# A change to a kernel

A Trainium2 kernel in raw Bass. Each change is traced through the code before it is run; then its result is given, and at the end why.

## The inputs

From the reference program:

~~~python
D_MODEL = 1024
BATCH = 1
SEQ = 1024
DEPTH = 1
DEC_BATCH = 1
DEC_SEQ = 64
PAST_LEN = 256
CHUNK = 64
HEAD_DIM = 64
N_FOX_HEADS = 8
N_SWA_HEADS = 8
N_SWA_KV = 2
SWA_GROUP = N_SWA_HEADS // N_SWA_KV
WINDOW = 128
WIN_CHUNKS = WINDOW // CHUNK
Q_BLOCK = 128
FOX_W = N_FOX_HEADS * HEAD_DIM
SWA_QW = N_SWA_HEADS * HEAD_DIM
SWA_KVW = N_SWA_KV * HEAD_DIM
MIX_W = FOX_W + SWA_QW
PROJ_W = 3 * FOX_W + N_FOX_HEADS + SWA_QW + 2 * SWA_KVW
N_GROUPS = 4
EXPERTS_PER_GROUP = 8
N_EXPERTS = N_GROUPS * EXPERTS_PER_GROUP
TOP_K = 2
D_EXPERT = 128
FORGET_BIAS = 4.0
EPS = 1e-6
SCALE = HEAD_DIM ** -0.5
F32 = jnp.float32
kernel_name = 'hybrid_fox_swa_hmoe_stream_step'
_drawn_inputs = setup_inputs
def setup_inputs(seed: int = 0) -> dict:
    key = jax.random.key(seed)
    ks = jax.random.split(key, 24)
    nrm = jax.random.normal
    L = DEPTH
    return {
        'x_prompt': nrm(ks[0], (BATCH, SEQ, D_MODEL), F32),
        'x_sample': nrm(ks[1], (DEC_BATCH, DEC_SEQ, D_MODEL), F32),
        'cache_fox_k': nrm(ks[2], (L, DEC_BATCH, PAST_LEN, N_FOX_HEADS, HEAD_DIM), F32),
        'cache_fox_v': nrm(ks[3], (L, DEC_BATCH, PAST_LEN, N_FOX_HEADS, HEAD_DIM), F32),
        'cache_fox_logf': jax.nn.log_sigmoid(FORGET_BIAS + nrm(ks[4], (L, DEC_BATCH, PAST_LEN, N_FOX_HEADS), F32)),
        'cache_swa_k': nrm(ks[5], (L, DEC_BATCH, WINDOW, N_SWA_KV, HEAD_DIM), F32),
        'cache_swa_v': nrm(ks[6], (L, DEC_BATCH, WINDOW, N_SWA_KV, HEAD_DIM), F32),
        'g_mix_norm': 1.0 + 0.02 * nrm(ks[7], (L, D_MODEL), F32),
        'w_in': nrm(ks[8], (L, D_MODEL, PROJ_W), F32) * D_MODEL ** -0.5,
        'b_forget': FORGET_BIAS + 0.1 * nrm(ks[9], (L, N_FOX_HEADS), F32),
        'swa_sinks': 0.5 * nrm(ks[10], (L, N_SWA_HEADS), F32),
        'g_fox_out': 1.0 + 0.02 * nrm(ks[11], (L, FOX_W), F32),
        'g_swa_out': 1.0 + 0.02 * nrm(ks[12], (L, SWA_QW), F32),
        'w_out': nrm(ks[13], (L, MIX_W, D_MODEL), F32) * MIX_W ** -0.5,
        'g_ffn_norm': 1.0 + 0.02 * nrm(ks[14], (L, D_MODEL), F32),
        'w_router_group': nrm(ks[15], (L, D_MODEL, N_GROUPS), F32) * D_MODEL ** -0.5,
        'b_router_group': 0.01 * nrm(ks[16], (L, N_GROUPS), F32),
        'w_router_expert': nrm(ks[17], (L, D_MODEL, N_EXPERTS), F32) * D_MODEL ** -0.5,
        'b_router_expert': 0.01 * nrm(ks[18], (L, N_EXPERTS), F32),
        'w_gate': nrm(ks[19], (L, N_EXPERTS, D_MODEL, D_EXPERT), F32) * D_MODEL ** -0.5,
        'w_up': nrm(ks[20], (L, N_EXPERTS, D_MODEL, D_EXPERT), F32) * D_MODEL ** -0.5,
        'w_down': nrm(ks[21], (L, N_EXPERTS, D_EXPERT, D_MODEL), F32) * D_EXPERT ** -0.5,
        'g_final': 1.0 + 0.02 * nrm(ks[22], (D_MODEL,), F32),
    }
def setup_inputs(seed=0):
    import zlib
    import numpy as np
    out = dict(_drawn_inputs(seed))
    spreads = {}
    factors = {'g_fox_out': 2.974,
     'b_router_group': 24.112,
     'b_router_expert': 5.239,
     'g_final': 7.943,
     'g_swa_out': 6.109,
     'g_ffn_norm': 4.204}
    for name, (base, spread) in spreads.items():
        noise = np.random.default_rng([zlib.crc32(name.encode()), seed]).standard_normal(out[name].shape)
        drawn = base * np.exp(spread * noise) if base else spread * noise
        out[name] = jnp.asarray(drawn.astype(out[name].dtype))
    for name, factor in factors.items():
        out[name] = (out[name] * factor).astype(out[name].dtype)
    return out
~~~

## The kernel

This version passes the check below. Parts that the changes do not touch are left out, as marked.

~~~python
from contextlib import ExitStack
import concourse.bass as bass
import numpy as np
from concourse import mybir
F32 = mybir.dt.float32
F32R = mybir.dt.float32r
BF16 = mybir.dt.bfloat16
I32 = mybir.dt.int32
ALU = mybir.AluOpType
ACT = mybir.ActivationFunctionType
AX = mybir.AxisListType
P = 128
D = 1024
C = D // P
SEQ, DEC, PAST, WIN = 1024, 64, 256, 128
NP_T = SEQ // P
NT = NP_T + 1
SAMPLE = NP_T
NK = NT + PAST // P
DH = 64
NH = 8
QKV = 3 * NH * DH
SWA = NH * DH + 2 * 2 * DH
PROJ = QKV + NH + SWA
GRP, EPG = 4, 8
NE = GRP * EPG
FE = 128
NOVER = 2 * NT * P // P - 2
NTILES = NE + NOVER
TOK = NT * P
SCALE = DH ** -0.5
EPS = 1e-6
# ... lines 33 to 39 stand in the diff
def build(nc, t):
    ctx = ExitStack()
    with ctx:
        def sb(name, shape, dt=F32):
            return ctx.enter_context(nc.sbuf_tensor(name, shape, dt))
        def sem(name):
            return ctx.enter_context(nc.semaphore(name))
        ds = bass.ds
        def sb_at(name, shape):
            at_ = -(-nc.sbuf_base // 32) * 32
            return sb(name, shape), at_
        def rounded(name, base, first, *shape):
            n_ = int(np.prod(shape))
            r = nc.alloc_sbuf_tensor_at(name, [P, n_], F32R, offset=base + 4 * first)
            return r[:, :] if len(shape) == 1 else r[:, :].rearrange("p (a b) -> p a b", b=shape[1])
        def cut(region, at, *shape):
            n = int(np.prod(shape))
            ap = region[:, at:at + n]
            if len(shape) == 2:
                ap = ap.rearrange("p (a b) -> p a b", b=shape[1])
            return ap
        big, big_at = sb_at("big", [P, C * PROJ])
        xh = rounded("xh", big_at, 0, NT * C, P)
        xl = rounded("xl", big_at, NT * D, NT * C, P)
        wf_raw, wf_lo = cut(big, 2 * NT * D, C, NH), rounded("wf_lo", big_at, 2 * NT * D, C, NH)
        assert 2 * NT * D + C * NH <= C * PROJ
        o_all = big[:, 0:NT * D].rearrange("p (t n) -> p t n", t=NT)
        free0 = NT * D
        kT = [cut(big, free0 + u * NK * P, NK * P) for u in range(2)]
        qT = [cut(big, free0 + 2 * NK * P + u * NT * P, NT * P) for u in range(2)]
        at = free0 + 2 * NK * P + 2 * NT * P
        prob = [cut(big, at + u * SEQ, SEQ) for u in range(2)]
        probT = [cut(big, at + (2 + u) * SEQ, SEQ) for u in range(2)]
        skT = [cut(big, free0 + v * (NT + 1) * P, (NT + 1) * P) for v in range(2)]
        at = free0 + 2 * (NT + 1) * P
        sqT = [cut(big, at + u * NT * P, NT * P) for u in range(2)]
        at += 2 * NT * P
        sprob = [cut(big, at + u * 4 * P, 2, 2 * P) for u in range(2)]
        sprobT = [cut(big, at + (2 + u) * 4 * P, 4 * P) for u in range(2)]
        xr = [cut(big, free0 + u * D, D) for u in range(2)]
        on = [cut(big, free0 + (2 + u) * D, D) for u in range(2)]
        hh = [cut(big, free0 + (4 + u) * D, D) for u in range(2)]
        hhT = cut(big, free0 + 6 * D, C, P)
        at = free0
        rt = {}
        for name in ("lem", "eq", "oh1", "oh2", "run", "rank", "pos", "tmp", "q"):
            rt[name] = cut(big, at, NT, NE)
            at += NT * NE
        qi = cut(big, at, NT * NE).bitcast(I32)
        at += NT * NE
        for name in ("lg", "ohg", "eqg"):
            rt[name] = cut(big, at, NT, GRP)
            at += NT * GRP
        small = {}
        for name in ("m0", "m1", "m2", "i0", "i1", "i2", "den", "pg", "e21", "w1", "w2", "p1", "p2"):
            small[name] = cut(big, at, NT)
            at += NT
        nov = cut(big, at, 7, NE)
        at += 7 * NE
        ovi = cut(big, at, 2 * NE).bitcast(I32)
        at += 2 * NE
        ovc = cut(big, at, NOVER, NE)
        at += NOVER * NE
        ovf = cut(big, at, NOVER)
        at += NOVER
        ex = {}
        for name in ("e", "s", "r", "a", "hid", "hidT"):
            ex[name] = [cut(big, at + u * FE, FE) for u in range(2)]
            at += 2 * FE
        logit_t = cut(big, at, NT, GRP + NE)
        at += NT * (GRP + NE)
        maskb = cut(big, at, NT * NE // 2).bitcast(BF16)
        at += NT * NE // 2
        runb = cut(big, at, NT * NE // 2).bitcast(BF16)
        at += NT * NE // 2
        idx = cut(big, at, 8).bitcast(I32)
# ... lines 116 to 122 stand in the diff
        w_out_h = rounded("w_out_h", fox_at, 0, C, D)
        swa = sb("swa", [P, NT * SWA])
        swa_t = swa[:, :].rearrange("p (t n) -> p t n", t=NT)
# ... lines 126 to 133 stand in the diff
        x = [cut(work, u * D, D) for u in range(2)]
        xn = [cut(work, (2 + u) * D, D) for u in range(2)]
        wg_raw = [cut(work, 4 * D, C, WG), cut(work, 0, C, WG)]
        wg_lo = [rounded("wg_lo0", work_at, 4 * D, C, WG), rounded("wg_lo1", work_at, 0, C, WG)]
        wg_hi = [rounded("wg_hi0", fox_at, NT * QKV, C, WG), rounded("wg_hi1", work_at, 2 * D, C, WG)]
        wf_hi = rounded("wf_hi", fox_at, NT * QKV + C * WG, C, NH)
        at = 0
        ck = cut(work, at, 2, (NH + 1) * DH)
        at += 2 * (NH + 1) * DH
        cv = cut(work, at, 2, NH * DH)
        at += 2 * NH * DH
        kst = cut(work, at, NK, DH + 1)
        at += NK * (DH + 1)
        qst = cut(work, at, NT, DH + 1)
        at += NT * (DH + 1)
        skv = cut(work, at, 2 * 2 * DH)
        at += 2 * 2 * DH
        assert at <= 4 * D
        sqst = cut(work, at, NT, P)
        at += NT * P
        assert at <= 6 * D
        at = NT * QKV + C * (WG + NH)
        lz = cut(fox, at, 3 * NT * NH)
        at += 3 * NT * NH
# ... lines 158 to 164 stand in the diff
        oTl = [rounded(f"oTl{u}", work_at, (2 + u) * D, C, P) for u in range(2)]
        cf = sb("cf", [P, 3 * P])
        ident, upto, ones = cf[:, 0:P], cf[:, P:2 * P], cf[:, 2 * P:3 * P]
        cb = sb("cb", [P, 4 * P + 2 * NH * P], BF16)
        identb, causal, before, onesb = (cb[:, n * P:(n + 1) * P] for n in range(4))
        alibi = cb[:, 4 * P:4 * P + 2 * NH * P]
# ... lines 171 to 176 stand in the diff
        nsink = sb("nsink", [P, NH])
        sraw = sb("sraw", [P, NH])
        br = sb("br", [P, GRP + NE])
        wr = sb("wr", [P, C * (GRP + NE)])
        wr_t = wr[:, :].rearrange("p (c e) -> p c e", c=C)
        lf = sb("lf", [P, NK * NH])
        lf_t = lf[:, :].rearrange("p (t h) -> p t h", t=NK)
        negc = sb("negc", [P, NK * (NH + 1)])
        negc_t = negc[:, :].rearrange("p (t h) -> p t h", t=NK)
        st = sb("st", [P, 16])
        eps = sb("eps", [P, 2])
        nm = sb("nm", [P, 16])
        rs = sb("rs", [P, 16])
        rc = sb("rc", [P, 8])
        wgt = sb("wgt", [P, 2 * NT])
        dest = sb("dest", [P, 2 * NT], I32)
        over = sb("over", [1, NOVER + 1], I32)
        ps = [ctx.enter_context(nc.psum_tensor(f"ps{b}", [P, 1024], F32)) for b in range(4)]
        bank = [ps[b // 2][:, 512 * (b % 2):512 * (b % 2) + 512] for b in range(8)]
        h_dram = nc.dram_tensor("h_rows", (TOK, D), F32, kind="Internal").ap()
        y_dram = nc.dram_tensor("y_rows", (2 * TOK, D), F32, kind="Internal").ap()
        id_dram = nc.dram_tensor("id_rows", (P * NTILES, 2), I32, kind="Internal").ap()
        names = """const_in gain_in small_in wf_in cache_in kv_out w_out_in g_late_in eps_set
            square_done rms_done rstd_done xn_done xT_done xh_done xl_done wg_hi_set wg_lo_set proj_done evac_v evac_s
            lf_v lf_s c_mm c_ready wo_hi_set wo_lo_set
            pad_set aug_set kv_staged st_T st_copied_s st_copied_v qk_done nmax_done exp_done pT_a pT_b cp_a cp_b pv_done o_done recip
            s_aug s_staged s_kT s_kcp s_qT_T s_qT_cp s_qk s_nm s_nmc s_exp s_sexp s_pT s_cpv s_cps s_pv s_rc s_od
            o_stat o_rms o_rstd on_done oT_done oTh_done oTl_done om_done x2_done h_stat h_rms h_rstd h_done h_out_a h_out_b hT_done hT_copied r_done
            r_step r_exp r_mask r_mm r_id id_init id_out id_in
            pool_went idx_set dst_set g_done gT_done gT_cs gT_cv gu_done e_done ev_step hid_done hidT_done hidT_cp dn_done y_cs y_cv hg_set
            v_idx v_g v_w v_gT v_gTc v_gu v_e v_s v_hid v_hT v_hTc v_dn v_y v_out experts_done
            f_acc f_stat f_rms f_rstd f_fin f_out_a f_out_b""".split()
        s = {n: sem(n) for n in names}
        wg_in = [sem(f"wg_in{u}") for u in range(2)]
        x_in = [sem(f"x_in{u}") for u in range(2)]
        xr_in = [sem(f"xr_in{u}") for u in range(2)]
        w_in_slot = [sem(f"w_in_slot{k}") for k in range(NSLOT)]
        g_in = [sem(f"g_in{u}") for u in range(4)]
        y_out = [sem(f"y_out{u}") for u in range(2)]
        y_in = [sem(f"y_in{u}") for u in range(4)]
        x_rows = t["x_prompt"].rearrange("a s d -> (a s) d")
        xs_rows = t["x_sample"].rearrange("a s d -> (a s) d")
        w_in_dram = t["w_in"].rearrange("l (p c) n -> p (l c) n", c=C)
        def wg_cols(g):
            at_ = g * WG + (NH if g >= FOX_G else 0)
            return w_in_dram[:, :, at_:at_ + WG]
        def wg_dest(g, i):
            to, c0 = (fox_t, g * WG) if g < FOX_G else (swa_t, (g - FOX_G) * WG)
            return to[:, i, c0:c0 + WG]
        def row(ap, n):
            return ap.rearrange("(a n) -> a n", a=1).broadcast_to([P, n])
        EVAC_V, EVAC_S = 3 + (NG * NT + 1) // 2, 3 + NG * NT // 2
        STEPS = [(u, i) for u in range(2) for i in range(NT)]
        NS = len(STEPS)
        nblk = [i + 1 for i in range(NP_T)] + [1 + PAST // P]
        TWO = [i for i in range(NT) if nblk[i] > 4]
        SG = [("q", 0, 4), ("q", 4, 8), ("q", 8, 9), ("k", 0, 4), ("k", 4, 8), ("k", 8, 11)]
        SG_AT = {2: 0, 3: 1, 4: 2, 5: 3, 6: 4, 7: 5}
        SSG = [(0, 4), (4, 8), (8, 9)]
        SSG_AT = {2: 0, 4: 1, 6: 2}
        WO_AT = (4, 8, 12, 16)
        def keytile(i, b):
            return b if i < SAMPLE else [NT, NT + 1, SAMPLE][b]
        def skeytile(i, b):
            return i - 1 + b if i < SAMPLE else [NT, SAMPLE][b]
        block = ctx.enter_context(nc.Block())
        @block.sync
        def _(sp):
            sp.dma_start(x[0], x_rows[0:P, :]).then_inc(x_in[0], 16)
            sp.dma_start(g0[:, :], row(t["g_mix_norm"].rearrange("l d -> (l d)"), D)).then_inc(s["gain_in"], 16)
            sp.dma_start(cf[:, :], t["const_f"]).then_inc(s["const_in"], 16)
            sp.dma_start(wg_raw[0], wg_cols(0)).then_inc(wg_in[0], 16)
            sp.dma_start(wf_raw, w_in_dram[:, :, QKV:QKV + NH]).then_inc(s["wf_in"], 16)
# ... lines 250 to 265 left out
                for u in range(2):
                    sp.wait_ge(s["xn_done"], j * 2 + (u - 1))
                    sp.dma_start(x[u], x_rows[ds(j * 2 * P + u * P, P), :]).then_inc(x_in[u], 16)
            sp.wait_ge(s["xn_done"], NT - 2)
            sp.dma_start(x[0][0:DEC, :], xs_rows).then_inc(x_in[0], 16)
            sp.wait_ge(s["xn_done"], NT)
            for g in range(1, NG):
                if g >= 2:
                    sp.wait_ge(s["proj_done"], NT * (g - 1))
                sp.dma_start(wg_raw[g % 2], wg_cols(g)).then_inc(wg_in[g % 2], 16)
            sp.wait_ge(s["proj_done"], NT * (NG - 1))
            sp.dma_start(ck[:, :, 0:NH * DH], t["cache_fox_k"].rearrange("l b (t p) h d -> p (l b t) (h d)", p=P)).then_inc(s["cache_in"], 16)
            sp.dma_start(cv[:, :, :], t["cache_fox_v"].rearrange("l b (t p) h d -> p (l b t) (h d)", p=P)).then_inc(s["cache_in"], 16)
            sp.dma_start(skv[:, 0:2 * DH], t["cache_swa_k"].rearrange("l b p h d -> p (l b h d)")).then_inc(s["cache_in"], 16)
            sp.dma_start(skv[:, 2 * DH:4 * DH], t["cache_swa_v"].rearrange("l b p h d -> p (l b h d)")).then_inc(s["cache_in"], 16)
            sp.wait_ge(s["evac_v"], EVAC_V)
            sp.wait_ge(s["evac_s"], EVAC_S)
            sp.dma_start(g0[:, :], row(t["g_ffn_norm"].rearrange("l d -> (l d)"), D)).then_inc(s["g_late_in"], 16)
            for n, name in ((1, "fox_k"), (2, "fox_v")):
                cols = slice(n * 512, (n + 1) * 512)
                sp.dma_start(t[name + "_prompt"].rearrange("l b (t p) h d -> p (l b t) (h d)", p=P),
                             fox_t[:, 0:NP_T, cols]).then_inc(s["kv_out"], 16)
                sp.dma_start(t[name + "_sample"].rearrange("l b s h d -> (l b s) (h d)"),
                             fox_t[0:DEC, SAMPLE, cols]).then_inc(s["kv_out"], 16)
            for n, name in ((4, "swa_k"), (5, "swa_v")):
                cols = slice(n * P, (n + 1) * P)
                sp.dma_start(t[name + "_prompt"].rearrange("l b s h d -> (l b s) (h d)"),
                             swa_t[:, NP_T - 1, cols]).then_inc(s["kv_out"], 16)
                sp.dma_start(t[name + "_sample"].rearrange("l b s h d -> (l b s) (h d)"),
                             swa_t[0:DEC, SAMPLE, cols]).then_inc(s["kv_out"], 16)
            sp.wait_ge(s["lf_v"], 3)
            sp.dma_start(t["fox_logf_prompt"].rearrange("l b (t p) h -> p (l b t) h", p=P),
                         lf_t[:, 0:NP_T, :]).then_inc(s["kv_out"], 16)
            sp.dma_start(t["fox_logf_sample"].rearrange("l b s h -> (l b s) h"),
                         lf_t[0:DEC, SAMPLE, :]).then_inc(s["kv_out"], 16)
            sp.wait_ge(s["kv_out"], 16 * 10)
            sp.wait_ge(s["pv_done"], 4 * NS)
            sp.wait_ge(s["kv_staged"], NH + 1)
            sp.dma_start(w_out_raw.rearrange("p (c n) -> p c n", c=C), t["w_out"].rearrange("l (c p) n -> p (l c) n", p=P)).then_inc(s["w_out_in"], 16)
            def expert(k, gate, up, down):
                sp.dma_start(wslot[k][:, 0:D].rearrange("p (c f) -> p c f", c=C), gate).then_inc(w_in_slot[k], 16)
                sp.dma_start(wslot[k][:, D:2 * D].rearrange("p (c f) -> p c f", c=C), up).then_inc(w_in_slot[k], 16)
                sp.dma_start(wslot[k][:, 2 * D:3 * D], down).then_inc(w_in_slot[k], 16)
            wg = t["w_gate"].rearrange("l e (p c) f -> (l e) p c f", c=C)
            wu = t["w_up"].rearrange("l e (p c) f -> (l e) p c f", c=C)
            wd = t["w_down"].rearrange("l e f d -> (l e) f d")
            sp.wait_ge(s["s_pv"], 2 * NS)
            for k in (0, 1):
                expert(k, wg[k], wu[k], wd[k])
            def load_xr(i, u, rows):
                src = x_rows[ds(i * P, P), :] if rows == P else xs_rows
                sp.dma_start(xr[u][0:rows, :], src).then_inc(xr_in[u], 16)
            for u in range(2):
                load_xr(u, u, P)
            def send_h(i, u):
                sp.wait_ge(s["h_done"], i + 1)
                sp.dma_start(h_dram[ds(i * P, P), :], hh[u]).then_inc(s["h_out_b" if u else "h_out_a"], 16)
            with sp.Fori(0, NP_T // 2 - 1) as j:
                for u in range(2):
                    sp.wait_ge(s["x2_done"], (j * 2 + (u + 1)) * 2)
                    load_xr(j * 2 + (u + 2), u, P)
                    send_h(j * 2 + u, u)
            sp.wait_ge(s["x2_done"], (NT - 2) * 2)
            load_xr(NT - 1, 0, DEC)
            for i in range(NT - 3, NT):
                send_h(i, i % 2)
# ... lines 332 to 341 stand in the diff
                for k in range(NSLOT):
                    sp.wait_ge(s["dn_done"], j * NSLOT + (k + 1 - NSLOT))
                    e = j * NSLOT + k
                    expert(k, wg[ds(e, 1)].rearrange("e p c f -> p (e c) f"), wu[ds(e, 1)].rearrange("e p c f -> p (e c) f"),
                           wd[ds(e, 1)].rearrange("e f d -> (e f) d"))
            sp.wait_ge(s["dn_done"], NE)
            sp.wait_ge(s["id_in"], 16)
            n_over = sp.value_load(over[0:1, 0:1], min_val=0, max_val=NOVER)
            with sp.If(n_over > 0):
                with sp.Fori(0, NOVER) as k:
                    with sp.If(k < n_over):
                        e = sp.value_load(over[0:1, ds(k + 1, 1)], min_val=0, max_val=NE - 1)
                        sp.wait_ge(s["v_dn"], k + 1)
                        for n, w in ((0, wg), (1, wu)):
                            sp.dma_start(wslot[0][:, n * D:(n + 1) * D].rearrange("p (c f) -> p c f", c=C),
                                         w[ds(e, 1)].rearrange("e p c f -> p (e c) f")).then_inc(s["v_w"], 16)
                        sp.dma_start(wslot[0][:, 2 * D:3 * D], wd[ds(e, 1)].rearrange("e f d -> (e f) d")).then_inc(s["v_w"], 16)
            sp.wait_ge(s["experts_done"], 1)
            def load_y(i, u, rows):
                sp.dma_start(ya[u][0:rows, :], y_dram[ds(i * P, rows), :]).then_inc(y_in[u], 16)
                sp.dma_start(yb[u][0:rows, :], y_dram[ds(i * P + TOK, rows), :]).then_inc(y_in[u], 16)
            def store(i, u):
                sp.wait_ge(s["f_fin"], i + 1)
                sp.dma_start(t["y_prompt"].rearrange("a s d -> (a s) d")[ds(i * P, P), :], fin[u]).then_inc(s["f_out_b" if u else "f_out_a"], 16)
            for i in range(4):
                load_y(i, i, P)
            for i in range(NT):
                if i + 4 < NT:
                    sp.wait_ge(s["f_acc"], i * 2 + 2)
                    load_y(i + 4, i % 4, P if i + 4 < SAMPLE else DEC)
                if i < SAMPLE:
                    store(i, i % 2)
            sp.wait_ge(s["f_fin"], NT)
            sp.dma_start(t["y_sample"].rearrange("a s d -> (a s) d"), fin[0][0:DEC, :]).then_inc(s["f_out_a"], 16)
            sp.wait_ge(s["f_out_a"], 16 * 5)
            sp.wait_ge(s["f_out_b"], 16 * 4)
        @block.gpsimd
        def _(pool):
            pool.wait_ge(s["proj_done"], NT * (NG - 1))
            pool.wait_ge(s["cache_in"], 64)
            pool.memset(qst[:, :, DH:DH + 1], 1.0 / SCALE).then_inc(s["pad_set"], 1)
            pool.memset(ck[:, :, NH * DH:], 0.0).then_inc(s["pad_set"], 1)
            pool.wait_ge(s["pad_set"], 2)
            def stage(h, done, first=False):
                if not first:
                    pool.wait_ge(s["st_T"], done)
                pool.tensor_copy(qst[:, :, 0:DH], fox_t[:, :, ds(h * DH, DH)])
                pool.tensor_copy(kst[:, 0:NT, 0:DH], fox_t[:, :, ds(h * DH + NH * DH, DH)])
                pool.tensor_copy(kst[:, NT:NK, 0:DH], ck[:, :, ds(h * DH, DH)])
                if first:
                    pool.wait_ge(s["c_ready"], 1)
                pool.tensor_copy(kst[:, :, DH:DH + 1], negc_t[:, :, ds(h, 1)]).then_inc(s["kv_staged"], 1)
            stage(0, 0, True)
            with pool.Fori(0, NH) as h:
                stage(h + 1, h * 6 + 6)
            def s_stage(g, done, first=False):
                if not first:
                    pool.wait_ge(s["s_qT_T"], done)
                pool.tensor_copy(sqst[:, :, 0:DH], swa_t[:, :, ds(g * DH, DH)])
                pool.tensor_copy(sqst[:, :, DH:P], swa_t[:, :, ds(g * DH + 4 * DH, DH)]).then_inc(s["s_staged"], 1)
            pool.wait_ge(s["evac_v"], EVAC_V)
            pool.wait_ge(s["evac_s"], EVAC_S)
            s_stage(0, 0, True)
# ... lines 405 to 413 stand in the diff
            for i in range(NT):
                for c in range(2):
                    n = 2 * i + c
                    pool.indirect_dma_start(
                        out=id_dram, out_offset=bass.IndirectOffsetOnAxis(ap=dest[:, n:n + 1], axis=0),
                        in_=ci[:, 2 * n:2 * n + 2], in_offset=None,
                        bounds_check=P * NTILES - 1, oob_is_err=False).then_inc(s["id_out"], 16)
            pool.wait_ge(s["hg_set"], 4)
            pool.wait_ge(s["id_in"], 16)
            for i in range(2):
                pool.wait_ge(s["h_out_a"], 16 * 5)
                pool.wait_ge(s["h_out_b"], 16 * 4)
            def gather(tt, k):
                pool.tensor_copy(idx[:, k:k + 1], ids[:, ds(tt * 2, 1)]).then_inc(s["idx_set"], 1)
                pool.wait_ge(s["idx_set"], tt + 1)
                pool.sem_inc(s["pool_went"], 1)
                pool.indirect_dma_start(
                    out=hg[k], out_offset=None, in_=h_dram,
                    in_offset=bass.IndirectOffsetOnAxis(ap=idx[:, k:k + 1], axis=0),
                    bounds_check=TOK - 1, oob_is_err=False).then_inc(g_in[k], 16)
            def scatter(tt, k):
                u = k % 2
                if not (isinstance(tt, int) and tt < 2):
                    pool.wait_ge(y_out[u], (tt - u) * 8)
                pool.tensor_copy(idx[:, 4 + u:5 + u], ids[:, ds(tt * 2 + 1, 1)]).then_inc(s["dst_set"], 1)
                pool.wait_ge(s["dst_set"], tt + 1)
                pool.wait_ge(s["y_cs"], tt + 1)
                pool.wait_ge(s["y_cv"], tt + 1)
                pool.sem_inc(s["pool_went"], 1)
                pool.indirect_dma_start(
                    out=y_dram, out_offset=bass.IndirectOffsetOnAxis(ap=idx[:, 4 + u:5 + u], axis=0),
                    in_=yo[u], in_offset=None,
                    bounds_check=2 * TOK - 1, oob_is_err=False).then_inc(y_out[u], 16)
            def rows_step(tt, k, more=True):
                if more:
                    pool.wait_ge(s["gT_done"], tt * 2 + 4)
                    gather(tt + 5, (k + 1) % 4)
                scatter(tt, k)
            for tt in range(4):
                gather(tt, tt)
            pool.wait_ge(s["gT_done"], 2)
            gather(4, 0)
            for tt in range(4):
                rows_step(tt, tt)
            with pool.Fori(1, NE // 4 - 2) as j:
                for k in range(4):
                    rows_step(j * 4 + k, k)
            for tt in range(NE - 8, NE):
                rows_step(tt, tt % 4, tt + 5 < NE)
            pool.wait_ge(y_out[0], 16 * NE // 2)
            pool.wait_ge(y_out[1], 16 * NE // 2)
            n_over = pool.value_load(over[0:1, 0:1], min_val=0, max_val=NOVER)
            with pool.If(n_over > 0):
                with pool.Fori(0, NOVER) as k:
                    with pool.If(k < n_over):
                        pool.tensor_copy(idx[:, 0:2], ids[:, ds(k * 2 + 2 * NE, 2)]).then_inc(s["v_idx"], 1)
                        pool.wait_ge(s["v_idx"], k + 1)
                        pool.sem_inc(s["pool_went"], 1)
                        pool.indirect_dma_start(
                            out=hg[0], out_offset=None, in_=h_dram,
                            in_offset=bass.IndirectOffsetOnAxis(ap=idx[:, 0:1], axis=0),
                            bounds_check=TOK - 1, oob_is_err=False).then_inc(s["v_g"], 16)
                        pool.wait_ge(s["v_y"], k * 2 + 2)
                        pool.sem_inc(s["pool_went"], 1)
                        pool.indirect_dma_start(
                            out=y_dram, out_offset=bass.IndirectOffsetOnAxis(ap=idx[:, 1:2], axis=0),
# ... lines 480 to 484 left out
        def _(act):
# ... lines 486 to 611 left out
            with act.Fori(0, 2) as it:
                sexp(it, 0)
                for k in range(NS):
# ... lines 615 to 620 left out
                    if k in WO_AT:
                        act.wait_ge(s["w_out_in"], 16)
                        c = it * (C // 2) + WO_AT.index(k)
                        act.activation(w_out_h[:, ds(c, 1), :].rearrange("p a n -> p (a n)"), fox[:, ds(c * D + w_out_at, D)],
                                       ACT.Copy).then_inc(s["wo_hi_set"], 1)
            act.wait_ge(s["s_od"], 2 * NS + 1)
            def norm_o(i, u):
                if not (isinstance(i, int) and i < 2):
                    act.wait_ge(s["oT_done"], i * 2 - 2)
                for v in range(2):
                    act.activation(on[u][:, 512 * v:512 * v + 512], o_all[:, ds(i, 1), 512 * v:512 * v + 512].rearrange("p a n -> p (a n)"),
# ... lines 632 to 640 left out
            def norm_h(i, u):
# ... lines 642 to 645 left out
                act.activation(hh[u], o_all[:, ds(i, 1), :].rearrange("p a n -> p (a n)"), ACT.Square,
# ... lines 647 to 649 left out
            def copy_hT(i):
                if not (isinstance(i, int) and i < 1):
                    act.wait_ge(s["r_done"], i)
# ... lines 653 to 696 left out
            def estep(tt, u, last=2):
                if last >= 1:
                    gate_exp(tt + 1, 1 - u)
                copy_hid(tt, u)
                if last >= 2:
                    copy_gT(tt + 2, u)
                copy_y(tt, u)
# ... lines 704 to 706 left out
            estep(0, 0)
            estep(1, 1)
            with act.Fori(1, NE // 2 - 1) as j:
                for u in range(2):
                    estep(j * 2 + u, u)
            estep(NE - 2, 0, 1)
            estep(NE - 1, 1, 0)
# ... lines 714 to 741 left out
        def _(dve):
# ... lines 743 to 748 left out
            def scale_x(i, u):
# ... lines 750 to 752 left out
                dve.scalar_tensor_tensor(out=xn[u], in0=x[u], scalar=st[:, 4 + u:5 + u], in1=g0[:, :],
# ... lines 754 to 910 left out
            with dve.Fori(0, 2) as it:
                smax(it, 0)
                smax(it, 1)
                for k in range(NS):
# ... lines 915 to 919 left out
                    if k in WO_AT:
                        c = it * (C // 2) + WO_AT.index(k)
                        dve.wait_ge(s["wo_hi_set"], c + 1)
                        dve.tensor_tensor(w_out_l[:, ds(c, 1), :].rearrange("p a n -> p (a n)"), fox[:, ds(c * D + w_out_at, D)],
# ... lines 924 to 927 left out
            def scale_o(i, u):
# ... lines 929 to 931 left out
                for v in range(2):
                    cols = slice(512 * v, 512 * v + 512)
                    dve.scalar_tensor_tensor(out=on[u][:, cols], in0=o_all[:, ds(i, 1), cols].rearrange("p a n -> p (a n)"),
# ... lines 935 to 944 left out
            def scale_h(i, u):
# ... lines 946 to 948 left out
                dve.scalar_tensor_tensor(out=hh[u], in0=o_all[:, ds(i, 1), :].rearrange("p a n -> p (a n)"),
                                         scalar=st[:, 14:15], in1=g0[:, :], op0=ALU.mult, op1=ALU.mult).then_inc(s["h_done"], 1)
# ... lines 951 to 975 left out
            dve.wait_ge(s["r_done"], NT)
# ... lines 977 to 1016 left out
            dve.wait_ge(s["r_mm"], 2)
# ... lines 1018 to 1079 left out
            def estep(tt, u, last=2):
                if last >= 2:
                    copy_gT(tt + 2, u)
                if last >= 1:
                    gate(tt + 1, 1 - u)
                copy_y(tt, u)
            estep(0, 0)
            estep(1, 1)
            with dve.Fori(1, NE // 2 - 1) as j:
                for u in range(2):
                    estep(j * 2 + u, u)
            estep(NE - 2, 0, 1)
            estep(NE - 1, 1, 0)
# ... lines 1093 to 1130 left out
        def _(pe):
# ... lines 1132 to 1351 left out
            def transpose_o(i, u):
# ... lines 1353 to 1357 left out
                for c in range(C):
                    mm = pe.transpose(bank[c // 4][:, (c % 4) * P:(c % 4) * P + P], on[u][:, c * P:(c + 1) * P], ident)
# ... lines 1360 to 1371 left out
            def transpose_h(i, u, last):
                pe.wait_ge(s["h_done"], i + 1)
                pe.wait_ge(s["oTl_done"], last * 2 + 2)
                if not (isinstance(i, int) and i < 1):
                    pe.wait_ge(s["hT_copied"], i * 2)
                src = hh[u].rearrange("p (k c) -> p c k", c=C)
# ... lines 1378 to 1381 left out
            def router(i):
# ... lines 1383 to 1386 left out
                mm.then_inc(s["r_done"], 1)
            def ostep(i, u, more=True):
                if not (isinstance(i, int) and i == NT - 1):
                    out_proj(i + 1, 1 - u)
                if not (isinstance(i, int) and i == 0):
                    router(i - 1)
                transpose_h(i, u, i + 2 if more else NT - 1)
                if more:
                    transpose_o(i + 3, 1 - u)
            pe.wait_ge(s["s_od"], 2 * NS + 1)
            transpose_o(0, 0)
            pe.wait_ge(s["wo_lo_set"], C)
            out_proj(0, 0, lambda: transpose_o(1, 1))
            transpose_o(2, 0)
            for i in (0, 1):
                ostep(i, i)
            with pe.Fori(1, 3) as j:
                for u in range(2):
                    ostep(j * 2 + u, u)
            for i in (6, 7, 8):
                ostep(i, i % 2, False)
            router(8)
            pe.wait_ge(s["r_mask"], 1)
            pe.matmul(bank[0][:, 0:NT * NE], before, maskb[:, :], start=True, stop=False)
            pe.matmul(bank[0][:, 0:NT * NE], onesb, runb[:, :], start=False, stop=True).then_inc(s["r_mm"], 1)
            pe.matmul(bank[1][:, 0:NE], onesb, runb[:, (NT - 1) * NE:NT * NE], start=True, stop=False)
            pe.matmul(bank[1][:, 0:NE], onesb, maskb[:, (NT - 1) * NE:NT * NE], start=False, stop=True).then_inc(s["r_mm"], 1)
            def transpose_g(u, sig):
                src = hg[u].rearrange("p (k c) -> p c k", c=C)
                for c in range(C):
                    mm = pe.transpose(bank[c // 4][:, (c % 4) * P:(c % 4) * P + P], src[:, c, :], ident)
                    if c % 4 == 3:
                        mm.then_inc(sig, 1)
            def gate_up(u, w, sig):
                wv = w[:, 0:2 * D].rearrange("p (m c f) -> p c m f", m=2, c=C)
                for c in range(C):
                    mm = pe.matmul(bank[2 + u][:, 0:2 * FE].rearrange("p (m f) -> p m f", m=2), hgT[u][:, c, :], wv[:, c, :, :],
                                   start=(c == 0), stop=(c == C - 1))
                mm.then_inc(sig, 1)
            def down(u, w, sig):
                for n in range(2):
                    mm = pe.matmul(bank[4 + n], ex["hidT"][u], w[:, 2 * D + 512 * n:2 * D + 512 * n + 512], start=True, stop=True)
                mm.then_inc(sig, 1)
            def tg(tt, j, k):
                pe.wait_ge(g_in[k], j * 16 + 16)
                if not (isinstance(tt, int) and tt < 1):
                    pe.wait_ge(s["gT_cs"], tt)
                    pe.wait_ge(s["gT_cv"], tt)
                transpose_g(k, s["gT_done"])
            def gu(tt, j, k):
                u = k % 2
                pe.wait_ge(w_in_slot[k], j * 48 + 48)
                pe.wait_ge(s["gT_cs"], tt + 1)
                pe.wait_ge(s["gT_cv"], tt + 1)
                if not (isinstance(tt, int) and tt < 2):
                    pe.wait_ge(s["hid_done"], tt - 1)
                gate_up(u, wslot[k], s["gu_done"])
            def hd(tt, k):
                u = k % 2
                pe.wait_ge(s["hid_done"], tt + 1)
                if not (isinstance(tt, int) and tt < 1):
                    pe.wait_ge(s["hidT_cp"], tt)
                pe.transpose(bank[6][:, 0:P], ex["hid"][u], ident).then_inc(s["hidT_done"], 1)
            def dn(tt, k):
                pe.wait_ge(s["hidT_cp"], tt + 1)
                if not (isinstance(tt, int) and tt < 1):
# ... lines 1453 to 1470 stand in the diff
                    estep(j * NSLOT + k, j, k)
            for tt in range(NE - NSLOT, NE):
                estep(tt, tt // NSLOT, tt % NSLOT, min(2, NE - 1 - tt))
            pe.sem_inc(s["v_dn"], 1)
            n_over = pe.value_load(over[0:1, 0:1], min_val=0, max_val=NOVER)
            with pe.If(n_over > 0):
                with pe.Fori(0, NOVER) as k:
                    with pe.If(k < n_over):
                        pe.wait_ge(s["v_g"], k * 16 + 16)
                        transpose_g(0, s["v_gT"])
                        pe.wait_ge(s["v_gTc"], k * 2 + 2)
                        pe.wait_ge(s["v_w"], k * 48 + 48)
                        gate_up(0, wslot[0], s["v_gu"])
                        pe.wait_ge(s["v_hid"], k + 1)
                        pe.transpose(bank[6][:, 0:P], ex["hid"][0], ident).then_inc(s["v_hT"], 1)
                        pe.wait_ge(s["v_hTc"], k + 1)
                        down(0, wslot[0], s["v_dn"])
            pe.wait_ge(s["experts_done"], 1)
_INS = ['x_prompt', 'x_sample', 'cache_fox_k', 'cache_fox_v', 'cache_fox_logf', 'cache_swa_k', 'cache_swa_v',
        'g_mix_norm', 'w_in', 'b_forget', 'swa_sinks', 'g_fox_out', 'g_swa_out', 'w_out', 'g_ffn_norm',
        'w_router_group', 'b_router_group', 'w_router_expert', 'b_router_expert', 'w_gate', 'w_up', 'w_down', 'g_final']
_OUTS = [('y_prompt', (1, SEQ, D)), ('y_sample', (1, DEC, D)),
         ('fox_k_prompt', (1, 1, SEQ, NH, DH)), ('fox_v_prompt', (1, 1, SEQ, NH, DH)), ('fox_logf_prompt', (1, 1, SEQ, NH)),
         ('swa_k_prompt', (1, 1, WIN, 2, DH)), ('swa_v_prompt', (1, 1, WIN, 2, DH)),
         ('fox_k_sample', (1, 1, DEC, NH, DH)), ('fox_v_sample', (1, 1, DEC, NH, DH)), ('fox_logf_sample', (1, 1, DEC, NH)),
         ('swa_k_sample', (1, 1, DEC, 2, DH)), ('swa_v_sample', (1, 1, DEC, 2, DH))]
def constants():
    r = np.arange(P)
    const_f = np.concatenate([np.eye(P), r[:, None] <= r[None, :], np.ones((P, P))], axis=1).astype(np.float32)
    causal = np.where(r[None, :] <= r[:, None], 0.0, -BIG)
    k = np.arange(2 * P)
    dist = np.abs(r[:, None] + P - k[None, :])
    behind = r[:, None] // 64 + 2 - k[None, :] // 64
    seen = (behind >= 0) & (behind <= 2)
    slope = 2.0 ** -(np.arange(NH) + 1.0)
    bias = np.where(seen[:, None, :], -slope[None, :, None] * dist[:, None, :], -BIG)
    bias = bias.reshape(P, 2, 4, 2 * P).transpose(0, 2, 1, 3).reshape(P, 2 * NH * P)
    const_b = np.concatenate([np.eye(P), causal, r[:, None] < r[None, :], np.ones((P, P)), bias], axis=1).astype(mybir.dt.np(BF16))
    tok = np.arange(NT)[None, :, None] * P + r[:, None, None]
    const_i = np.stack([np.broadcast_to(tok, (P, NT, 2)), tok + TOK * np.arange(2)[None, None, :]], axis=-1)
    const_i = const_i.reshape(P, NT * 4).astype(np.int32)
    exists = (np.arange(NT)[None, :] * P + r[:, None]) < SEQ + DEC
    const_r = np.concatenate([np.broadcast_to(np.arange(NE), (P, NE)), exists], axis=1).astype(np.float32)
    return {"const_f": const_f, "const_b": const_b, "const_i": const_i, "const_r": const_r}
def kernel(**inputs):
    import concourse.bacc as _bacc
    from concourse.bass_utils import run_bass_kernel_spmd as _run
    nc = _bacc.Bacc("TRN2", target_bir_lowering=False, num_devices=1)
    arrays, t = {}, {}
    for name, a in [(n, inputs[n]) for n in _INS] + list(constants().items()):
        a = np.ascontiguousarray(a)
        arrays[f"in_{name}"] = a
        t[name] = nc.dram_tensor(f"in_{name}", a.shape, mybir.dt.from_np(a.dtype), kind="ExternalInput").ap()
    for name, shape in _OUTS:
        t[name] = nc.dram_tensor(f"out_{name}", shape, F32, kind="ExternalOutput").ap()
    build(nc, t)
    r = _run(nc, [arrays], core_ids=[0])
    return tuple(r.results[0][f"out_{name}"] for name, _ in _OUTS)
~~~

## The check

Each version is built for the chip and then run in the instruction-level simulator with its race detector on. The run must end, and the outputs must be finite and agree with the reference within bounds. A version can fail by a data race, a semaphore race, a deadlock, NaN or inf, wrong values, a read of memory that it has not written, or a refusal by the build. The simulator fills memory that was never written with NaN and refuses most reads of bytes that still belong to an earlier tile. The race detector takes semaphore waits and drains, with what follows from them, as order. Queue order serves between TensorE's matmuls and transposes, except in the row-tile case below; on another engine it does not order a compute instruction's write after an earlier compute instruction's read, whatever the distance. It also counts as data races, when nothing orders them, two engines on one PSUM bank and 32-partition quadrant, reads included; two matmuls from different row tiles of one tiling mode into one bank and quadrant; and two Pool instructions in which different Q7 cores both read or both write the same 16 partitions, the cores being counted from each operand's start partition. A wait on an engine's compute instruction covers its earlier compute instructions. Most reads of SBUF or PSUM bytes last written under another tensor's name are refused, padding included.

## Change 1, to the kernel above

~~~diff
--- before.py
+++ after.py
@@ -33,7 +33,7 @@
 BIG = 1.0e30
 SKIP = 1 << 20
 WSLOT = 3 * D
-NSLOT = 4
+NSLOT = 8
 WG = 256
 NG = (PROJ - NH) // WG
 FOX_G = QKV // WG
@@ -116,7 +116,7 @@
         at += 8
         ids = cut(big, at, 2 * NTILES).bitcast(I32)
         at += 2 * NTILES
-        assert at <= C * PROJ - 2 * D
+        assert at <= C * PROJ - WSLOT
         fin = [cut(big, free0 + 7 * D + u * D, D) for u in range(2)]
         fox, fox_at = sb_at("fox", [P, NT * QKV + WSLOT])
         fox_t = fox[:, 0:NT * QKV].rearrange("p (t n) -> p t n", t=NT)
@@ -126,8 +126,9 @@
         w_out_at = NT * QKV + WSLOT - C * D
         w_out_raw = fox[:, w_out_at:w_out_at + C * D]
         w_out_l = rounded("w_out_l", fox_at, w_out_at, C, D)
-        wslot = [cut(swa, 0, WSLOT), cut(swa, WSLOT, WSLOT), cut(fox, 0, WSLOT), cut(fox, WSLOT, WSLOT)]
-        assert C * D <= w_out_at and 2 * WSLOT <= NT * SWA
+        wslot = ([cut(swa, k * WSLOT, WSLOT) for k in range(2)] + [cut(fox, k * WSLOT, WSLOT) for k in range(5)]
+                 + [cut(big, C * PROJ - WSLOT, WSLOT)])
+        assert C * D <= w_out_at and 2 * WSLOT <= NT * SWA and 5 * WSLOT + D <= NT * QKV + WSLOT
         ya = [cut(fox, 2 * WSLOT + u * D, D) for u in range(4)]
         yb = [cut(fox, 2 * WSLOT + (4 + u) * D, D) for u in range(4)]
         work, work_at = sb_at("work", [P, 6 * D])
@@ -158,7 +159,6 @@
         lsum = cut(fox, at, NK * NH)
         lsum_t = cut(fox, at, NK, NH)
         assert at + NK * NH <= NT * QKV + WSLOT
-        hg = [cut(work, u * D, D) for u in range(2)] + [cut(big, C * PROJ - (2 - u) * D, D) for u in range(2)]
         hgT = [cut(work, (2 + u) * D, C, P) for u in range(2)]
         yo = [cut(work, (4 + u) * D, D) for u in range(2)]
         oTh = [rounded(f"oTh{u}", work_at, u * D, C, P) for u in range(2)]
@@ -171,6 +171,7 @@
         ci = sb("ci", [P, NT * 4], I32)
         cr = sb("cr", [P, NE + NT])
         g0 = sb("g0", [P, D])
+        hg = [cut(work, 0, D), cut(work, D, D), cut(fox, 5 * WSLOT, D), g0[:, :]]
         g1 = sb("g1", [P, D])
         bf = sb("bf", [P, NH])
         sink = sb("sink", [P, NH])
@@ -332,10 +333,12 @@
             sp.wait_ge(s["on_done"], 2 * NT)
             sp.dma_start(g1[:, :], row(t["g_final"], D)).then_inc(s["g_late_in"], 16)
             sp.wait_ge(s["om_done"], NT)
-            for k in (2, 3):
+            for k in (2, 3, 4):
                 expert(k, wg[k], wu[k], wd[k])
             sp.wait_ge(s["r_id"], 1)
             sp.dma_start(id_dram.rearrange("(p t) w -> p (t w)", p=P), ids[:, :]).then_inc(s["id_init"], 16)
+            for k in (5, 6, 7):
+                expert(k, wg[k], wu[k], wd[k])
             sp.wait_ge(s["id_out"], 16 * 2 * NT)
             sp.dma_start(ids[:, :], id_dram.rearrange("(p t) w -> p (t w)", p=P)).then_inc(s["id_in"], 16)
             with sp.Fori(1, NE // NSLOT) as j:
@@ -405,9 +408,10 @@
             with pool.Fori(0, 4) as g:
                 s_stage(g + 1, g * 3 + 3)
             pool.wait_ge(s["om_done"], NT)
+            pool.wait_ge(s["h_done"], NT)
             for k in range(4):
                 pool.memset(hg[k], 0.0).then_inc(s["hg_set"], 1)
-            pool.wait_ge(s["r_mm"], 2)
+            pool.wait_ge(s["r_done"], NT)
             pool.memset(ids[:, :], SKIP).then_inc(s["r_id"], 1)
             pool.wait_ge(s["id_init"], 16)
             pool.wait_ge(s["r_mask"], 2)
@@ -1453,18 +1457,18 @@
                     pe.wait_ge(s["y_cs"], tt)
                     pe.wait_ge(s["y_cv"], tt)
                 down(k % 2, wslot[k], s["dn_done"])
-            def estep(tt, j4, k, last=2):
+            def estep(tt, j, k, last=2):
                 if last >= 1:
-                    gu(tt + 1, j4 + (k + 1) // NSLOT, (k + 1) % NSLOT)
+                    gu(tt + 1, j + (k + 1) // NSLOT, (k + 1) % NSLOT)
                 hd(tt, k)
                 if last >= 2:
-                    tg(tt + 2, j4 + (k + 2) // 4, (k + 2) % 4)
+                    tg(tt + 2, j * 2 + (k + 2) // 4, (k + 2) % 4)
                 dn(tt, k)
             pe.wait_ge(s["r_mask"], 3)
             tg(0, 0, 0)
             tg(1, 0, 1)
             gu(0, 0, 0)
-            for tt in range(4):
+            for tt in range(NSLOT):
                 estep(tt, 0, tt)
             with pe.Fori(1, NE // NSLOT - 1) as j:
                 for k in range(NSLOT):
~~~

### Trace

1. The hunks in order.
   - `NSLOT` goes from 4 to 8, which changes the weight loops on SP and PE.
   - The `big` assert becomes `at <= C * PROJ - WSLOT`.
   - `wslot` becomes two slots in `swa`, five in `fox` and one at the end of `big`.
   - The old `hg` line goes. The new one keeps two buffers in `work` and puts `hg[2]` at `fox` 5*WSLOT and `hg[3]` in `g0`.
   - SP loads slots 2 to 4 after `om_done`, and slots 5 to 7 after `r_id`.
   - Pool gains `wait_ge(s["h_done"], NT)` before the `hg` memsets. Ahead of the `ids` memset, `wait_ge(s["r_mm"], 2)` becomes `wait_ge(s["r_done"], NT)`.
   - PE's `estep` takes `j`, `tg` gets `j * 2 + (k + 2) // 4`, and the first loop runs NSLOT times.

2. Layout of `big`, in fp32 columns. C*PROJ = 8*2312 = 18496 and free0 = 9216. Nine `rt` arrays of 288 reach 11808, and `qi` reaches 12096. `lg/ohg/eqg` reach 12204, thirteen `small` arrays reach 12321, `nov` 12545 and `ovi` 12609. With NOVER = 16, `ovc` ends at 13121 and `ovf` at 13137. `ex` ends at 14673, `logit_t` at 14997, `maskb` at 15141, `runb` at 15285 and `idx` at 15293. `ids` is 15293 to 15389. The new limit is 18496 - 3072 = 15424, so the assert holds by 35 columns. `wslot[7]` is 15424 to 18496.

3. Layout of `fox`: 13824 + 3072 = 16896 columns. Slots 2 to 6 fill 0 to 15360, and `hg[2]` fills 15360 to 16384, which the new assert admits. `w_out_h` (0 to 8192) and `w_out_l` (8704 to 16896) lie under these. Their last readers are the output projection matmuls, and both SP and Pool first wait `om_done >= NT`. `ya/yb` lie in 6144 to 14336 and are loaded only after `experts_done`. No clash appears here.

4. Is `hg[3] = g0` free when Pool zeroes it? Its last printed reader is `scale_h`, whose `scalar_tensor_tensor` takes `in1=g0[:, :]` and increments `h_done`. The added `pool.wait_ge(s["h_done"], NT)` covers all nine. The new wait is exactly the one this buffer needs.

5. PE indices. At tt = 5, k = 5, `tg(7, 0*2 + 7//4 = 1, 3)` waits `g_in[3] >= 32`, the second gather into that buffer. At tt = 14 (j = 1, k = 6) `tg(16, 2 + 2 = 4, 0)` waits 80, the fifth gather, which is tile 16. At tt = 7 `gu(8, 1, 0)` waits `w_in_slot[0] >= 96`. The `Fori` runs j = 1, 2 (tiles 8 to 23) and the tail runs 24 to 31; the last `gu(31, 3, 7)` waits 192. SP's refill runs j = 1 to 3, giving four fills of 48 per slot. Its wait at j = 1, k = 0 is `dn_done >= 1`, after tile 0's last use of the slot. The counts agree.

6. Is there a cycle around `r_id`? SP now waits `r_id` after loading slots 2 to 4, as it did after two slots. Pool's memset needs `r_done = 9`, `h_done` and `om_done`, all of which come from loads that SP has already issued. Slots 5 to 7 stand before SP's `id_out` wait and wait on nothing. No deadlock.

7. `wslot[7]` also overlies `hhT` (9216 + 6144 = 15360 to 16384), which the router reads. SP loads it after `r_id`, which follows `r_done >= NT`, so the reads are over. `fin` (16384 to 18432) belongs to the final phase, in which `y` loads follow `experts_done`.

8. The replaced wait needs its own check: what else held the bytes of `ids`, columns 15293 to 15389? `hh[u]` is at `free0 + (4 + u) * D`, so `hh[1]` is 14336 to 15360. Columns 15293 to 15359 of `big` are therefore both the last 67 columns of `hh[1]` and the first 67 of `ids`. `hhT` supplies the remaining overlap.

9. Readers of `hh[1]`. PE's `transpose_h` is one, finished by `r_done = 9`, since PE finishes in program order. The other is the store `sp.dma_start(h_dram[ds(i * P, P), :], hh[u]).then_inc(s["h_out_b" if u else "h_out_a"], 16)`. For u = 1 the tiles are 1, 3, 5, 7, and the last completes at `h_out_b = 64`. It starts once `h_done >= 8`.

10. Does anything Pool has waited on imply `h_out_b >= 64`? `om_done` comes from the output projection, and `h_done` from VectorE after writing `hh`. `r_done = 9` comes from PE's `router(8)`, which depends on `transpose_h(8)` of `hh[0]`. Tile 7 is the last writer of `hh[1]`, so no later tile has a slot-reuse reason to wait for its store; tile 8 reuses `hh[0]`, whose matter is `h_out_a`. Parts of `norm_h` and `scale_h` are left out, but nothing printed waits on that last count. Pool's own `wait_ge(s["h_out_b"], 16 * 4)` stands after the `ids` memset, before the gathers.

11. What did `r_mm` carry? PE raises it after `r_mask >= 1`, which is set once the masks exist. `maskb` and `runb` lie at 14997 to 15285, also inside `hh[1]`, so their writer had to be ordered after the same store. The lines between `dve.wait_ge(s["r_done"], NT)` and `dve.wait_ge(s["r_mm"], 2)` are left out, but a wait there on `h_out_b` is what would make the earlier version safe, and `r_mm` would pass it to Pool. `r_done` is raised before it.

12. Could the store's completion be implied by SP's queue? SP waits on no `h_out` before `r_id`, and it raises nothing on which Pool depends at that point. The Trainium skill's DMA page says that only the full completion increment shows a DMA is done, and that an issuing engine's queue gives no such order. So the `ids` memset writes `SKIP` over bytes that the tile 7 store may still read.

13. Weighing. Layout, slot counts, `g0` reuse and the semaphore chain hold. The moved wait leaves Pool's write of `ids` unordered with the DMA read of `hh[1]`, and the detector judges order by semaphores, so it should be reported whatever the timing. Corrupted `h_rows` values would be only a possible consequence. The forecast is a data race at `pool.memset(ids[:, :], SKIP)`.

Verdict before the run: it fails with a data race (chance of passing: 9 in 100).

### Result

The version failed with a data race.

~~~text
RaceCondition: Single-core race (core 0)
WRITE(big) without proper synchronization with prior op READ(big) that updates h_out_b to 64, but this WRITE only waited on h_out_b >= 48. The prior op is SDMA packets on HWDGE queue of SP (qSPDynamicHW) engines 0,1,2,3,4,5,6,7,8,9,10,11,12,13,14,15 (#71 on engine 0).
Prior Instruction I-217 :  SP DMACopy wait:S[h_done]>=8 out=[dt.float32@h_rows_set+917504:[[1024, 128], [1, 1024]]] in=[dt.float32@big_set+14336:[[18496, 128], [1, 1024]]] queue=qSPDynamicHW mode=Copy oob_is_err=True cce_op=AluOpType.bypass single_packet=False ant_dge_precooked=True  update:S[h_out_b]+=16
Current Instruction I-526 :  PL Memset wait:S[r_done]>=9 out=[dt.int32@big_set+15293:[[18496, 128], [1, 96]]] mode=Const constant=1048576  update:S[r_id]++1
~~~

## Trying a fix

Steps 8 to 12 found this fault. I-217 is the tile 7 store of `hh[1]`, from column 14336, raising `h_out_b` to 64; I-526 is the `ids` memset at 15293, with only 48 covered. A Pool wait for 64 supplies the order and keeps the earlier `r_done` start.

~~~diff
--- before.py
+++ after.py
@@ -413,4 +413,5 @@
                 pool.memset(hg[k], 0.0).then_inc(s["hg_set"], 1)
             pool.wait_ge(s["r_done"], NT)
+            pool.wait_ge(s["h_out_b"], 16 * 4)
             pool.memset(ids[:, :], SKIP).then_inc(s["r_id"], 1)
             pool.wait_ge(s["id_init"], 16)
~~~

The four odd-tile stores raise `h_out_b` to exactly 64, so the memset follows the last read of `hh[1]`. SP issues all four before it waits on `r_id`, so no cycle arises, and no column moves. `wslot[7]` starts at 15424, past `hh[1]`, and `r_done` covers the `hhT` reads. The remaining risk is a second fault in left-out lines that use the reused regions; the printed counts and layout make that less likely than a pass. Chance of passing: 87 in 100.

The patched version passed the check.

The run confirms that the wait for `h_out_b` at 64 orders the memset after the tile 7 store; the patched version was not run on a chip. The patch cures the fault and keeps the new layout. It gives up the overlap of the `ids` memset, and so of `r_id` and the loads of slots 5 to 7, with that store. Restoring the `r_mm` wait would likely also serve, but that rests on left-out lines.

## Why change 1 failed

The rule, from the Trainium skill's DMA page and the message: only the full completion increment shows a DMA is done. Before the change the memset waited `r_mm` >= 2, which PE raises after `r_mask`, likely behind a VectorE wait on the stores in left-out lines. Without that order a chip could send `SKIP` into `h_rows` (not run).

The trace in hindsight. Step 8 decided it by laying `ids` over `hh[1]`; steps 9 and 10 found the store and the missing full count. Step 11's account of what `r_mm` carried rests on left-out VectorE lines, and step 10 also allowed for left-out parts of `norm_h` and `scale_h`; the message settles step 10, while step 11 stays likely. The first result settled no doubt about the later phases, but the patched version keeps the slot layout, `g0` as `hg[3]` and the PE indices, and it passed.

To carry over. When a change swaps a wait for an earlier semaphore ahead of a write into a reused region, list every reader of the overlaid bytes, DMA stores included, and check that the waits that remain before the write, taken together, cover each of them, as the wait for the full completion count does here for the tile 7 store.
